# A change to a kernel

A Trainium2 kernel in Tile. Each change is traced through the code before it is run; then its result is given, and at the end why.

## The inputs

From the reference program:

~~~python
D_MODEL = 1024
BATCH = 1
SEQ = 1024
DEPTH = 1
N_MEM = 256
EPS = 1e-6
S5_WIDTH = D_MODEL // 2
S5_GROUP = 16
S5_GROUPS = S5_WIDTH // S5_GROUP
S5_STATE = 64
DT_MIN = 1e-3
DT_MAX = 1e-1
M_WIDTH = D_MODEL // 2
M_HEADS = 4
M_HEAD_DIM = M_WIDTH // M_HEADS
M_CONV = 4
M_CHUNK = 128
X_HEADS = 4
X_HEAD_DIM = D_MODEL // X_HEADS
D_FF = ((8 * D_MODEL // 3 + 255) // 256) * 256
FFN_CONV = 3
IN_WIDTHS = (S5_WIDTH, M_WIDTH, M_WIDTH, M_WIDTH, M_WIDTH, M_HEADS, M_HEADS, 2 * D_MODEL)
IN_WIDTH = sum(IN_WIDTHS)
kernel_name = "hybrid_s5_mlstm_gated_xattn_convffn"
~~~

The reference program's inputs, by name, type and shape:

~~~text
x: float32 [1, 1024, 1024]
mem: float32 [1, 256, 1024]
mix_norm_g: float32 [1, 1024]
w_in: float32 [1, 1024, 4616]
s5_lam_re: float32 [1, 32, 64]
s5_lam_im: float32 [1, 32, 64]
s5_b_re: float32 [1, 32, 64, 16]
s5_b_im: float32 [1, 32, 64, 16]
s5_c_re: float32 [1, 32, 16, 64]
s5_c_im: float32 [1, 32, 16, 64]
s5_d: float32 [1, 32, 16]
s5_log_dt: float32 [1, 32]
s5_w_glu: float32 [1, 512, 512]
s5_b_glu: float32 [1, 512]
m_conv_w: float32 [1, 4, 1024]
m_conv_b: float32 [1, 1024]
m_b_i: float32 [1, 4]
m_b_f: float32 [1, 4]
m_norm_g: float32 [1, 512]
w_br_s5: float32 [1, 512, 1024]
w_br_m: float32 [1, 512, 1024]
b_gate: float32 [1, 2048]
w_out: float32 [1, 1024, 1024]
x_norm_g: float32 [1, 1024]
mem_norm_g: float32 [1, 1024]
x_wq: float32 [1, 1024, 1024]
x_wkv: float32 [1, 1024, 2048]
x_wo: float32 [1, 1024, 1024]
f_norm_g: float32 [1, 1024]
f_w_up: float32 [1, 1024, 5632]
f_conv_w: float32 [1, 3, 5632]
f_conv_b: float32 [1, 5632]
f_w_down: float32 [1, 2816, 1024]
final_norm_g: float32 [1024]
~~~

## The kernel

This version passes the check below. Parts that the changes do not touch are left out, as marked.

~~~python
from contextlib import ExitStack
import functools
import math
import concourse.bass as bass
import concourse.tile as tile
from concourse import mybir
from concourse._compat import with_exitstack
from concourse.masks import make_identity
F32 = mybir.dt.float32
F32R = mybir.dt.float32r
I32 = mybir.dt.int32
AF = mybir.ActivationFunctionType
ALU = mybir.AluOpType
AX = mybir.AxisListType
PSUM = bass.MemoryType.PSUM
DRAM = bass.MemoryType.DRAM
P = 128
T = 1024
D = 1024
KD = D // P
NCH = T // P
EPS = 1e-6
MAGIC = 12582912.0
# ... lines 24 to 27 left out
DFF = 2816
NF = DFF // P
NH = 4
GROUPS = 32
CHG = 16
STATES = 64
BLK = 8
NBLK = T // BLK
PAIRS = GROUPS // 2
QP = 4
NS = 24
NV = 4
NR = 4
NZ = 6
NY = 18
NWARM = 8
ORDER = (
    "p0 r0 v0 p1 v1 g0 p2 r1 j0 m0 j1 m1 j2 m2 p3 s0 j3 m3 s1 s3 s2 y0 a0 a1 r2 a2 a3 r3 a4 y1 "
    "y2 y3 a5 a6 a7 "
).split()
QKV = (
    "k0 v0 q2 k1 v1 q3 k2 v2 k3 q4 v3 k4 v4 q5 k5 v5 v6 k6 v7 q6 k7 a0 a1 q7 "
).split()
COLS = {}
_at = 0
# ... lines 53 to 59 left out
NCOLS = _at
def _f32r(v):
    import numpy as np
    b = np.float32(v).view(np.uint32).astype(np.int64)
    b = (b + 0x800) & ~0xFFF
    return float(np.uint32(b).view(np.float32))
# ... lines 66 to 69 left out
def hybrid_layer(ctx: ExitStack, tc: tile.TileContext, a):
    nc = tc.nc
    cp = ctx.enter_context(tc.tile_pool(name="cp", bufs=1))
    sp = ctx.enter_context(tc.tile_pool(name="sp", bufs=1))
    wp = ctx.enter_context(tc.tile_pool(name="wp", bufs=2))
    sm = ctx.enter_context(tc.tile_pool(name="sm", bufs=1))
    pm = ctx.enter_context(tc.tile_pool(name="pm", bufs=1, space=PSUM))
    dr = ctx.enter_context(tc.tile_pool(name="dr", bufs=1, space=DRAM))
    seq = [0]
    def nm(s):
        seq[0] += 1
        return f"{s}_{seq[0]}"
    def S(dt=F32, shape=(P, T)):
        return sp.tile(list(shape), dt, tag="S", bufs=NS, name=nm("S"))
    def R(dt=F32):
        return sp.tile([P, T], dt, tag="R", bufs=NR, name=nm("R"))
    def Z(dt=F32):
        return sp.tile([P, T], dt, tag="Z", bufs=NZ, name=nm("Z"))
    def Y(dt=F32):
        return Yw(dt)[:, :512]
    def Yw(dt=F32):
        return sp.tile([P, 520], dt, tag="Y", bufs=NY, name=nm("Y"))
    def VV(dt=F32):
        return sp.tile([P, 1032], dt, tag="VV", bufs=NV, name=nm("VV"))
    def psM():
        return pm.tile([P, T], F32, tag="M", bufs=2, name=nm("M"))
    def psA():
        return pm.tile([P, 512], F32, tag="A", bufs=4, name=nm("A"))
    def small(shape, tag, bufs=1, dt=F32):
        return sm.tile(list(shape), dt, tag=tag, bufs=bufs, name=nm(tag))
    V, A, G, PE = nc.vector, nc.scalar, nc.gpsimd, nc.tensor
    cols = cp.tile([P, NCOLS], F32, name="cols")
    A.dma_start(out=cols[:, :KD], in_=a["cols"][:, :KD])
    A.dma_start(out=cols[:, KD:], in_=a["cols"][:, KD:])
    def col(name, i=0, n=1):
        o, _ = COLS[name]
        return cols[:, o + i : o + i + n]
    ident = cp.tile([P, P], F32, name="ident")
    make_identity(nc, ident)
    ones = cp.tile([P, 1], F32, name="ones")
    G.memset(ones, 1.0)
    mask = cp.tile([P, P], F32, name="mask")
# ... lines 112 to 114 left out
    ctab = cp.tile([P, NBLK], F32, name="ctab")
    G.iota(ctab, pattern=[[1, NBLK]], base=0, channel_multiplier=0,
           allow_small_or_imprecise_dtypes=True)
    delta = cp.tile([P, CHG], F32, name="delta")
    V.tensor_tensor(out=delta[0:32], in0=ident[0:32, 0:CHG], in1=ident[0:32, CHG : 2 * CHG], op=ALU.add)
    halfpi = cp.tile([P, 1], F32, name="halfpi")
    V.memset(halfpi, math.pi / 2)
    mhalf = cp.tile([P, 8], F32, name="mhalf")
    V.memset(mhalf, -0.5)
    warm = cp.tile([P, P], F32, name="warm")
# ... lines 125 to 128 left out
    class Halves:
        def __init__(self, tiles):
            self.tiles = tiles
        def __getitem__(self, key):
            w = key[1]
            i = w.start // 512
            return self.tiles[i][:, w.start - 512 * i : w.stop - 512 * i]
    def split(hi, lo, src, lo_eng=None):
        A.copy(out=hi, in_=src)
        (lo_eng or V).tensor_tensor(out=lo, in0=src, in1=hi.bitcast(F32), op=ALU.subtract)
    wcount = [0]
    low = [V, V]
    def load_w(src, shape, alloc=None):
        fw = shape[0] * shape[1]
        raw = wp.tile([P, T], F32, tag="WR", name=nm("WR"))[:, :fw]
        nc.sync.dma_start(out=raw.rearrange("p (k n) -> p k n", k=shape[0]), in_=src)
        if alloc is None:
            hi = wp.tile([P, T], F32R, tag="WH", name=nm("WH"))[:, :fw]
            lo = wp.tile([P, T], F32R, tag="WL", name=nm("WL"))[:, :fw]
        else:
            hi, lo = alloc(F32R)[:, :fw], alloc(F32R)[:, :fw]
        wcount[0] += 1
        split(hi, lo, raw, low[wcount[0] % 2])
        return (hi.rearrange("p (k n) -> p k n", k=shape[0]),
                lo.rearrange("p (k n) -> p k n", k=shape[0]))
    def gemm_part(ps, wk, xh, xl, width, first, last):
        wh, wl = wk
        spans = [(s, min(s + 512, width)) for s in range(0, width, 512)]
        for lhsT, rhs, is_first, is_last in ((wh, xh, True, False), (wh, xl, False, False), (wl, xh, False, True)):
            for s, e in spans:
                PE.matmul(ps[:, s:e], lhsT, rhs[:, s:e], start=first and is_first, stop=last and is_last)
    def ntile(src, xs, nk=KD, width=T):
        wh, wl = load_w(src, (nk, P))
        ps = psM()
        for k in range(nk):
            gemm_part(ps, (wh[:, k, :], wl[:, k, :]), xs[k][0], xs[k][1], width, k == 0, k == nk - 1)
        return ps
    def rstd_col(sq, n, out, more=(), alloc=None):
        ntt = out.shape[1]
        t = small([P, 8], "ms", 2)
        if more:
            pss = [psA() for _ in range(ntt)]
            for i, s_ in enumerate([sq[0], *more]):
                for j in range(ntt):
                    PE.matmul(pss[j][:, 0:1], s_[:, j * P : j * P + P], ones[:, 0:1], start=i == 0, stop=i == len(more))
            for j in range(ntt):
                V.tensor_scalar(out=t[:, j : j + 1], in0=pss[j][:, 0:1], scalar1=1.0 / n, scalar2=EPS, op0=ALU.mult, op1=ALU.add)
        else:
            ps = (alloc or psA)()
            for j in range(ntt):
                PE.matmul(ps[:, j : j + 1], sq[j // 4][:, (j % 4) * P : (j % 4) * P + P], ones[:, 0:1], start=True, stop=True)
            V.tensor_scalar(out=t[:, :ntt], in0=ps[:, :ntt], scalar1=1.0 / n, scalar2=EPS, op0=ALU.mult, op1=ALU.add)
        G.tensor_tensor(out=out, in0=t[:, :ntt], in1=mhalf[:, :ntt], op=ALU.pow)
    def bcast_col(cvec, halves):
        for i, ps in enumerate(halves):
            for j in range(4):
                PE.matmul(ps[:, j * P : (j + 1) * P], cvec[:, 4 * i + j : 4 * i + j + 1].broadcast_to([P, P]),
                          ident, start=True, stop=True)
    def rstd_bc(rcol, out):
        h = [psA(), psA()]
        bcast_col(rcol, h)
        for i in range(2):
            A.copy(out=out[:, 512 * i : 512 * i + 512], in_=h[i])
    def sq_acc(acc, x, first):
        if first:
            A.activation(out=acc, in_=x, func=AF.Square)
        else:
            t = Y()[:, : x.shape[1]]
            A.activation(out=t, in_=x, func=AF.Square)
            V.tensor_tensor(out=acc, in0=acc, in1=t, op=ALU.add)
    def scaled_split(x, g, hi, lo):
        A.activation(out=hi, in_=x, func=AF.Copy, scale=g)
        V.scalar_tensor_tensor(out=lo, in0=x, scalar=g, in1=hi.bitcast(F32), op0=ALU.mult, op1=ALU.subtract)
        return hi, lo
    v_tiles = [VV() for _ in range(4)]
    vt4 = [v.rearrange("p (c h d) -> p c h d", c=2, h=NH) for v in v_tiles]
    for v in vt4:
        G.memset(v[:, :, :, P : P + 1], 1.0)
    def vone(c, h):
        return vt4[c // 2][:, c % 2, h, :]
# ... lines 209 to 211 left out
    for k in range(KD):
        wh, wl = load_w(a["w_u"][k].unsqueeze(1), (1, 384))
        xr = R()
        xh, xl = S(F32R), S(F32R)
        hx.append((xh, xl))
        halves = [slice(0, 512), slice(512, T)]
        parts = [halves] if k else [[halves[0]], [halves[1]]]
        for p_ in parts:
            w = slice(p_[0].start, p_[-1].stop)
            nc.sync.dma_start(out=xr[:, w], in_=a["xT"][k][:, w])
            scaled_split(xr[:, w], col("mix_g", k), xh[:, w], xl[:, w])
        for i in range(2):
            sq_acc(sqs[i], xr[:, halves[i]], k == 0)
        for p_ in parts:
            for w_, x_, f, l in ((wh, xh, True, False), (wh, xl, False, False), (wl, xh, False, True)):
                for j in range(3):
                    for h in p_:
                        PE.matmul(pus[j][h.start // 512], w_[:, 0, j * P : (j + 1) * P], x_[:, h],
                                  start=k == 0 and f, stop=k == KD - 1 and l)
    r1 = cp.tile([P, 8], F32, name="r1")
    rb = R()
    Ud = dr.tile([GROUPS, CHG, BLK * NBLK], F32, name="Ud")
    Yd = dr.tile([4, P, T], F32, name="Yd")
    Kd = dr.tile([GROUPS, CHG, 7 * CHG + P], F32, name="Kd")
    for j in range(4):
        if j == 3:
            p3 = ntile(a["w_in"][0], hx)
            pus.append([p3[:, :512], p3[:, 512:]])
        u = R()
        uv = u.rearrange("p (s c) -> p c s", s=BLK)[:, :, ::-1]
        for i in range(2):
            uh = uv[:, 64 * i : 64 * i + 64]
            A.copy(out=uh, in_=pus[j][i].rearrange("p (c s) -> p c s", s=BLK))
            if j == 0 and i == 0:
                rstd_col(sqs, D, r1)
                rstd_bc(r1, rb)
# ... lines 248 to 267 left out
    def frac(dst, src, tmp):
        V.tensor_scalar(out=tmp, in0=src, scalar1=MAGIC, scalar2=-MAGIC, op0=ALU.add, op1=ALU.add)
        V.tensor_tensor(out=dst, in0=src, in1=tmp, op=ALU.subtract)
    def sincos(cos_out, sin_out, f, t1, t2):
        A.activation(out=t1, in_=f, func=AF.Sin, scale=math.pi)
        A.activation(out=t2, in_=f, func=AF.Abs)
        A.activation(out=t2, in_=t2, func=AF.Sin, scale=-math.pi, bias=halfpi)
        V.scalar_tensor_tensor(out=sin_out, in0=t1, scalar=2.0, in1=t2, op0=ALU.mult, op1=ALU.mult)
        V.tensor_tensor(out=t2, in0=t1, in1=t1, op=ALU.mult)
        V.tensor_scalar(out=cos_out, in0=t2, scalar1=-2.0, scalar2=1.0, op0=ALU.mult, op1=ALU.add)
    def cmul(e, re, im, ar, ai, br, bi, t1, t2):
        e.tensor_tensor(out=re, in0=ar, in1=br, op=ALU.mult)
        e.tensor_tensor(out=t1, in0=ai, in1=bi, op=ALU.mult)
        e.tensor_tensor(out=im, in0=ar, in1=bi, op=ALU.mult)
        e.tensor_tensor(out=t2, in0=ai, in1=br, op=ALU.mult)
        e.tensor_tensor(out=re, in0=re, in1=t1, op=ALU.subtract)
        e.tensor_tensor(out=im, in0=im, in1=t2, op=ALU.add)
    BC = S()
# ... lines 286 to 296 left out
    def tv(i, w=PAIRS):
        return tm[:, i * PAIRS : i * PAIRS + w]
# ... lines 299 to 315 left out
    for m in (1, BLK):
        fa, fb, fc, t_ = tv(3), tv(4), tv(5), tv(6)
        V.tensor_scalar_mul(fa, thf, TC1 * m)
        frac(fa, fa, t_)
        V.tensor_scalar_mul(fb, thf, TC2 * m)
        frac(fb, fb, t_)
        V.tensor_scalar_mul(fc, thl, TC1 * m)
        frac(fc, fc, t_)
        V.tensor_tensor(out=fb, in0=fb, in1=fc, op=ALU.add)
        V.scalar_tensor_tensor(out=fb, in0=thf, scalar=TC3 * m, in1=fb, op0=ALU.mult, op1=ALU.add)
        V.scalar_tensor_tensor(out=fb, in0=thl, scalar=TC2 * m, in1=fb, op0=ALU.mult, op1=ALU.add)
        if m == 1:
            V.tensor_tensor(out=f1, in0=fa, in1=fb, op=ALU.add)
            frac(f1, f1, t_)
        else:
            tr = small([P, PAIRS], "tr", 1, F32R)
# ... lines 332 to 372 left out
    def qv(t):
        return t.rearrange("p (q c) -> p q c", q=QP)
    def q4(t):
        return t.rearrange("p (q j h) -> p q j h", q=QP, j=BLK)
    def s5_params(qi):
        q0 = qi * QP
        def bco(x):
            return bcv[:, x, q0 : q0 + QP, :].unsqueeze(2).broadcast_to([P, QP, BLK, CHG])
        def pwo(x, j0):
            return pw[:, x, j0 : j0 + BLK, q0 : q0 + QP].rearrange("p j q -> p q j").unsqueeze(3).broadcast_to([P, QP, BLK, CHG])
        ab = [Y(), Y()]
        t_ = [Y(), Y()]
        hj = [t.rearrange("p (q h j) -> p q j h", q=QP, j=BLK) for t in (*ab, *t_)]
        cmul(V, hj[0], hj[1], bco(0), bco(1), pwo(0, 0), pwo(1, 0), hj[2], hj[3])
        abt = []
        for x in range(2):
            pt = psA()
            for q in range(QP):
                PE.transpose(pt[:, q * P : (q + 1) * P], qv(ab[x])[:, q], ident)
            t = Y()
            A.copy(out=t, in_=pt)
            abt.append(qv(t))
        ca = [Y(), Y()]
        t_ = [Y(), Y()]
        cmul(V, q4(ca[0]), q4(ca[1]), bco(2), bco(3), pwo(0, 1), pwo(2, 1), q4(t_[0]), q4(t_[1]))
        kk = Y()
        bd = kk[:, :256].rearrange("p (x q g h) -> p x q g h", x=2, q=QP, g=2)
        G.memset(kk[:, :256], 0.0)
        for x in range(2):
            for g in range(2):
                rows = slice(64 * g, 64 * g + 64)
                A.copy(out=bd[rows, x, :, g, :], in_=bcv[rows, x, q0 : q0 + QP, :])
        pk = psA()
# ... lines 406 to 420 left out
        for g in range(2):
            e = Y()
            for x in range(2):
                A.copy(out=e[64 * x : 64 * x + 64], in_=ca[x][64 * g : 64 * g + 64])
            es.append(qv(e))
        return abt, es
    def s5_run(qi, abt, es):
# ... lines 428 to 465 left out
        L = NBLK - 1
        sts = []
        for g in range(2):
            st = qv(Y())
            V.memset(st[:, :, 0:1], 0.0)
            rows = slice(64 * g, 64 * g + 64)
            V.tensor_tensor(out=st[0:64, :, 1:], in0=c1_[rows, :, :L], in1=c2_[rows, :, :L], op=ALU.subtract)
            V.tensor_tensor(out=st[64:128, :, 1:], in0=c3_[rows, :, :L], in1=c4_[rows, :, :L], op=ALU.add)
            sts.append(st)
        yt = [Y(), Y()]
        ytv = [t.rearrange("p (s q g h) -> p s q g h", s=4, q=QP, g=2) for t in yt]
# ... lines 477 to 487 left out
        for i in range(2):
            pt = psA()
            for s in range(4):
                PE.transpose(pt[:, s * P : (s + 1) * P], ytv[i][:, s].rearrange("p q g h -> p (q g h)"), ident)
            A.copy(out=yv[:, 4 * i : 4 * i + 4], in_=pt.rearrange("p (s c) -> p s c", s=4))
        nc.sync.dma_start(out=Yd[qi], in_=y)
    gate_if = small([P, 2, NH, NCH], "gate_if")
    KG = ((0, 3), (3, 6), (6, 8))
    def v_half(half):
        wv = []
        for k0, k1 in KG:
            n_ = (k1 - k0) * 260
            raw = wp.tile([P, T], F32, tag="WR", name=nm("WR"))[:, :n_]
            nc.sync.dma_start(out=raw.rearrange("p (k n) -> p k n", n=260), in_=a["w_v"][half, k0:k1].rearrange("k p n -> p k n"))
            hi, lo = S(F32R)[:, :n_], S(F32R)[:, :n_]
            split(hi, lo, raw)
            for k in range(k0, k1):
                wv.append((hi[:, (k - k0) * 260 : (k - k0 + 1) * 260], lo[:, (k - k0) * 260 : (k - k0 + 1) * 260]))
        for tt in range(NCH):
            ps = psM()[:, :260]
            tok = slice(tt * P, tt * P + P)
            for k in range(KD):
                wh, wl = wv[k]
# ... lines 511 to 513 left out
                PE.matmul(ps, xl, wh, start=False, stop=k == KD - 1)
            A.activation(out=vt4[tt // 2][:, tt % 2, 2 * half : 2 * half + 2, :P], in_=ps[:, :256].rearrange("p (h d) -> p h d", h=2),
                         func=AF.Copy, scale=r1[:, tt : tt + 1])
            A.activation(out=gate_if[:, half, :, tt], in_=ps[:, 256:260], func=AF.Copy, scale=r1[:, tt : tt + 1])
    gcol = small([P, 3, 32], "gcol")
    decay = small([P, 32], "decay")
    Rd = dr.tile([2, 32, P], F32, name="Rd")
    DSC = P ** -0.5
    def gate_rows():
        gr = S()
        def row(i):
            return gr[0:32, i * P : (i + 1) * P]
        pg = psA()
        for x in range(2):
            PE.transpose(pg[0:32, x * P : (x + 1) * P], gate_if[:, x].rearrange("p h c -> p (h c)"), ident)
        ig, xf, ls, bcum, aa_, cmax, Mx, tmpr = [row(i) for i in range(8)]
        bi, bf = col("b_i")[0:32], col("b_f")[0:32]
# ... lines 531 to 544 left out
        for i in range(2):
            PE.matmul(pg2[0:1, 32 * i : 32 * i + 32], gm[0:32, i : i + 1], ident[0:32, 0:32], start=True, stop=True)
        mr = S()[:, : 192].rearrange("p (x c) -> p x c", x=6)
        V.tensor_copy(out=mr[0:1, 0:2, :].rearrange("p x c -> p (x c)"), in_=pg2[0:1, 0:64])
        for h in range(NH):
            hs = slice(8 * h, 8 * h + 8)
            V.tensor_tensor_scan(out=mr[0:1, 2, hs], data0=mr[0:1, 0, hs], data1=mr[0:1, 1, hs], initial=0.0,
                                 op0=ALU.add, op1=ALU.max)
        V.memset(mr[0:1, 3, :], 0.0)
        mnv = mr[0:1, 2, :].rearrange("p (h c) -> p h c", h=NH)
        mpv = mr[0:1, 3, :].rearrange("p (h c) -> p h c", h=NH)
        V.tensor_copy(out=mpv[:, :, 1:], in_=mnv[:, :, : NCH - 1])
        V.tensor_tensor(out=mr[0:1, 4, :], in0=mr[0:1, 0, :], in1=mr[0:1, 3, :], op=ALU.add)
        V.tensor_tensor(out=mr[0:1, 4, :], in0=mr[0:1, 4, :], in1=mr[0:1, 2, :], op=ALU.subtract)
# ... lines 559 to 575 left out
        pg4 = psA()
        for i, r_ in enumerate((aa_, ls, ig)):
            PE.transpose(pg4[:, 32 * i : 32 * i + 32], r_, ident[0:32, 0:32])
        V.tensor_copy(out=gcol[:, 0:2].rearrange("p x c -> p (x c)"), in_=pg4[:, 0:64])
        V.tensor_scalar_mul(gcol[:, 2], pg4[:, 64:96], DSC)
    def proj_head(h):
        qk = []
        for i in range(2):
# ... lines 584 to 591 left out
            A.activation(out=acc, in_=acc, func=AF.Silu)
            qk.append(acc)
        ps = ntile(a["w_in"][9 + h], hx)
        so = S()
# ... lines 596 to 598 left out
    def mlstm_head(h, qt, kt, so):
        c8 = slice(8 * h, 8 * h + 8)
        dm, qw = [], []
        for i in range(2):
            d_, q_ = Y(), Y()
            dm.append(d_)
            qw.append(q_)
            c4 = slice(8 * h + 4 * i, 8 * h + 4 * i + 4)
            nc.sync.dma_start(out=d_, in_=Rd[0, c4].rearrange("c t -> (c t)").partition_broadcast(P))
            nc.sync.dma_start(out=q_, in_=Rd[1, c4].rearrange("c t -> (c t)").partition_broadcast(P))
# ... lines 609 to 614 left out
        for i in range(2):
            pt = psA()
            for c in range(4):
                PE.transpose(pt[:, c * P : (c + 1) * P], kt[:, (4 * i + c) * P : (4 * i + c + 1) * P], ident)
            V.tensor_tensor(out=qv(kw[i]), in0=qv(pt),
                            in1=gcol[:, 2, 8 * h + 4 * i : 8 * h + 4 * i + 4].unsqueeze(2).broadcast_to([P, 4, P]), op=ALU.mult)
        def ch(t, c):
            return t[c // 4][:, (c % 4) * P : (c % 4) * P + P]
        def cst(c):
            return Cs[c // 4][:, c % 4, :]
        for c0 in range(0, NCH - 1, 3):
            pc = psA()
            cr = range(c0, min(c0 + 3, NCH - 1))
            for c in cr:
                PE.matmul(pc[:, (c - c0) * 129 : (c - c0 + 1) * 129], ch(kw, c), vone(c, h), start=True, stop=True)
# ... lines 630 to 636 left out
        for i in range(2):
            pq = psA()
            for c in range(4 * i, 4 * i + 4):
                cs_ = slice(c * P, c * P + P)
                PE.matmul(pq[:, (c % 4) * P : (c % 4) * P + P], kt[:, cs_], qt[:, cs_], start=True, stop=True)
            V.scalar_tensor_tensor(out=dm[i], in0=pq, scalar=DSC, in1=dm[i], op0=ALU.mult, op1=ALU.mult)
        sot = [Y(), Y()]
        for i in range(2):
            pt = psA()
            for c in range(4):
                PE.transpose(pt[:, c * P : (c + 1) * P], so[:, (4 * i + c) * P : (4 * i + c + 1) * P], ident)
            A.copy(out=sot[i], in_=pt)
        dc = small([P, 4, NCH], "dc", 2)
        for c0 in range(0, NCH, 2):
            pq = psA()[:, :258].rearrange("p (c d) -> p c d", c=2)
            for c in (c0, c0 + 1):
# ... lines 653 to 669 left out
        for i in range(2):
            V.tensor_tensor(out=qv(sot[i]), in0=qv(sot[i]), in1=dc[:, 3, 4 * i : 4 * i + 4].unsqueeze(2).broadcast_to([P, 4, P]), op=ALU.mult)
            pt = psA()
            for c in range(4):
                PE.transpose(pt[:, c * P : (c + 1) * P], ch(sot, 4 * i + c), ident)
            A.activation(out=ymt[i], in_=pt, func=AF.Copy, scale=col("m_g", h))
        return ymt
    def gate_tile(i, n):
        ps = ntile(a["w_in"][13 + 8 * i + n], hx)
        gt = R()
        V.tensor_tensor(out=gt, in0=ps, in1=rb, op=ALU.mult)
        A.activation(out=gt, in_=gt, func=AF.Sigmoid, bias=col("b_gate", 8 * i + n))
        return gt
    merged, mgs = [], []
    def merge_tile(i, n, ys, gt=None):
        gt = gt or gate_tile(i, n)
        pb = ntile(a["w_br"][i, n], ys, nk=4)
        if i == 1:
            merged.append([Y(), Y()])
            for j in range(2):
                hs = slice(512 * j, 512 * j + 512)
                V.tensor_tensor(out=merged[n][j], in0=gt[:, hs], in1=pb[:, hs], op=ALU.mult)
            return
        hi, lo = S(F32R) if n < 4 else Z(F32R), Halves([Y(F32R), Y(F32R)])
        for j in range(2):
            hs = slice(512 * j, 512 * j + 512)
            m_ = merged[n][j]
            V.tensor_tensor(out=gt[:, hs], in0=gt[:, hs], in1=pb[:, hs], op=ALU.mult)
            V.tensor_tensor(out=m_, in0=m_, in1=gt[:, hs], op=ALU.add)
            split(hi[:, hs], lo[:, hs], m_)
        mgs.append((hi, lo))
    prm, hp, ym, ymf, ysp = {}, {}, {}, {}, {}
    def ym_split(h):
        hi, lo = S(F32R), S(F32R)
        for i in range(2):
            hs = slice(512 * i, 512 * i + 512)
            split(hi[:, hs], lo[:, hs], ymf[h][i])
        ym[h] = (hi, lo)
    def y_load(j):
        y = Z()
        nc.sync.dma_start(out=y, in_=Yd[j])
        A.activation(out=y, in_=y, func=AF.Gelu_apprx_tanh)
        hi, lo = (VV(F32R)[:, :T], VV(F32R)[:, :T]) if j < 2 else (S(F32R), S(F32R))
        split(hi, lo, y)
        ysp[j] = (hi, lo, y)
    for step in ORDER:
# ... lines 716 to 737 left out
    for j in range(4):
        ps = ntile(a["w_glu"][j], ysp, nk=4)
        hi, lo = (S(F32R), S(F32R)) if j < 2 else (VV(F32R)[:, :T], VV(F32R)[:, :T])
        for i in range(2):
            hs = slice(512 * i, 512 * i + 512)
            A.activation(out=ps[:, hs], in_=ps[:, hs], func=AF.Sigmoid, bias=col("b_glu", j))
            y_ = ysp[j][2][:, hs]
            V.tensor_tensor(out=y_, in0=y_, in1=ps[:, hs], op=ALU.mult)
            split(hi[:, hs], lo[:, hs], y_)
        y2.append((hi, lo))
    early.append(gate_tile(0, 1))
    for n in range(KD):
        merge_tile(0, n, y2, early[n] if n < 2 else None)
    X1d = dr.tile([KD, P, T], F32, name="X1d")
    def resid(ws, xs, x_of, g_name, alloc):
# ... lines 753 to 755 left out
        for n in range(KD):
# ... lines 757 to 759 left out
            for j in range(2):
                hs = slice(512 * j, 512 * j + 512)
                xj = xt[:, hs]
                V.tensor_tensor(out=xj, in0=xj, in1=ps[:, hs], op=ALU.add)
# ... lines 764 to 770 left out
            A.dma_start(out=X1d[n], in_=xt)
            xg_.append((hi, lo))
        return xg_, sq
    def x_load(n):
        t = S()
        A.dma_start(out=t, in_=a["xT"][n])
        return t
    x1g, sq1 = resid(a["w_out"], mgs, x_load, "x_g",
                     lambda n: (VV(F32R)[:, :T], VV(F32R)[:, :T]) if n < 2 else (S(F32R), S(F32R)))
    NM = 256
    mhv = []
    mzt = Z()
    msq = [mzt[:, :512]]
    mt_ = mzt[:, 512:]
    for i in range(2):
        mr_ = Z()
        A.dma_start(out=mr_.rearrange("p (k m) -> p k m", k=4), in_=a["memT"][i])
        mh_, ml_ = S(F32R), S(F32R)
        for k4 in range(4):
            w = slice(k4 * NM, (k4 + 1) * NM)
            scaled_split(mr_[:, w], col("mem_g", 4 * i + k4), mh_[:, w], ml_[:, w])
            if i == 0 and k4 == 0:
                A.activation(out=msq[0][:, :NM], in_=mr_[:, w], func=AF.Square)
            else:
                A.activation(out=mt_[:, :NM], in_=mr_[:, w], func=AF.Square)
                V.tensor_tensor(out=msq[0][:, :NM], in0=msq[0][:, :NM], in1=mt_[:, :NM], op=ALU.add)
            mhv.append((mh_[:, w], ml_[:, w]))
    rm = cp.tile([P, 2], F32, name="rm")
    r2 = cp.tile([P, 8], F32, name="r2")
    rmb = cp.tile([P, NM], F32, name="rmb")
    Kt = [(R(F32R), Z(F32R)), (R(F32R), Z(F32R))]
    kv_k = [[t[:, (n % 4) * NM : (n % 4) * NM + NM] for t in Kt[n // 4]] for n in range(KD)]
    qx = []
    def q_tile(n):
        ps = ntile(a["w_q"][n], x1g)
        q0 = S(F32R)
        q_ = [(q0[:, :512], q0[:, 512:]), (Y(F32R), Y(F32R))]
        for j in range(2):
            split(*q_[j], ps[:, 512 * j : 512 * j + 512])
        qx.append(q_)
    def k_tile(n):
        ps = ntile(a["w_k"][n], mhv, width=NM)
        kf = Y()[:, :NM]
        V.tensor_tensor(out=kf, in0=ps[:, :NM], in1=rmb, op=ALU.mult)
        split(*kv_k[n], kf)
    def v_step(pv, k):
        wh, wl = load_w(a["w_vv"][k].unsqueeze(1), (1, D))
        for m in range(2):
            ms = slice(m * P, m * P + P)
            mh_, ml_ = mhv[k][0][:, ms], mhv[k][1][:, ms]
            for lhsT, rhs, f, l in ((mh_, wh, True, False), (mh_, wl, False, False), (ml_, wh, False, True)):
                for j in range(2):
                    PE.matmul(pv[2 * m + j], lhsT, rhs[:, 0, 512 * j : 512 * j + 512], start=k == 0 and f, stop=k == KD - 1 and l)
    low[:] = [V, V]
    q_tile(0)
    q_tile(1)
    rstd_col(msq, D, rm)
    rstd_col(sq1, D, r2)
    pmb = psA()
    for j in range(2):
        PE.matmul(pmb[:, j * P : (j + 1) * P], rm[:, j : j + 1].broadcast_to([P, P]), ident, start=True, stop=True)
    A.copy(out=rmb, in_=pmb[:, :NM])
    r2s = cp.tile([P, 8], F32, name="r2s")
    V.tensor_scalar_mul(r2s, r2, 256.0 ** -0.5)
    r2n = cp.tile([P, 8], F32, name="r2n")
    V.tensor_scalar_mul(r2n, r2, -(256.0 ** -0.5))
    pes = {}
    def att_probs(t0, h):
        ps = psA()
        for i in range(2):
            tok = slice((t0 + i) % 4 * P, ((t0 + i) % 4 + 1) * P)
            for d in range(2):
                (qh, ql), (kh, kl) = qx[2 * h + d][t0 // 4], kv_k[2 * h + d]
                for lhsT, rhs, f, l in ((qh, kh, d == 0, False), (qh, kl, False, False), (ql, kh, False, d == 1)):
                    PE.matmul(ps[:, i * NM : (i + 1) * NM], lhsT[:, tok], rhs, start=f, stop=l)
        mx = small([P, 4, 2], "mx", 3)
        V.reduce_max(out=mx[:, 0], in_=ps.rearrange("p (i m) -> p i m", i=2), axis=AX.X)
        V.tensor_tensor(out=mx[:, 1], in0=mx[:, 0], in1=r2n[:, t0 : t0 + 2], op=ALU.mult)
        pe = wp.tile([P, T], F32, tag="WR", name=nm("WR"))[:, :512] if h % 2 and (t0 or h > 2) else Y()
        for i in range(2):
            A.activation(out=pe[:, i * NM : (i + 1) * NM], in_=ps[:, i * NM : (i + 1) * NM], func=AF.Exp,
                         scale=r2s[:, t0 + i : t0 + i + 1], bias=mx[:, 1, i : i + 1], accum_out=mx[:, 2, i : i + 1])
        V.reciprocal(out=mx[:, 3], in_=mx[:, 2])
        pev = pe.rearrange("p (i m) -> p i m", i=2)
        V.tensor_tensor(out=pev, in0=pev, in1=mx[:, 3].unsqueeze(2).broadcast_to([P, 2, NM]), op=ALU.mult)
        return pe
    pv = [psA() for _ in range(4)]
    for step in QKV:
        n = int(step[1])
        if step[0] == "k":
            k_tile(n)
        elif step[0] == "q":
            q_tile(n)
        elif step[0] == "a":
            pes[n] = att_probs(0, n)
        else:
            v_step(pv, n)
        if step == "v7":
            Vt = [(R(F32R), R(F32R)), (Z(F32R), Z(F32R))]
            for m in range(2):
                for j in range(2):
                    js = slice(512 * j, 512 * j + 512)
                    scaled_split(pv[2 * m + j], rm[:, m : m + 1], Vt[m][0][:, js], Vt[m][1][:, js])
    oT = [(S(F32R), S(F32R)) for n in range(KD)]
    def att_turn(pe):
        pt = psA()
        for m in range(2):
            for i in range(2):
                PE.transpose(pt[:, (2 * m + i) * P : (2 * m + i + 1) * P], pe[:, i * NM + m * P : i * NM + (m + 1) * P], ident)
        pT = VV(F32R)
        ph, pl = pT[:, :512], pT[:, 512:1024]
        split(ph, pl, pt)
        return ph, pl
    def att_values(t0, h, ph, pl):
        w = slice(t0 * P, (t0 + 2) * P)
        po = psA()
        for d in range(2):
            o = po[:, d * NM : (d + 1) * NM]
            ns = slice((2 * h + d) * P, (2 * h + d + 1) * P)
            for m in range(2):
                ms = slice(m * NM, (m + 1) * NM)
                for lhsT, rhs, f, l in ((Vt[m][0], ph, m == 0, False), (Vt[m][0], pl, False, False), (Vt[m][1], ph, False, m == 1)):
                    PE.matmul(o, lhsT[:, ns], rhs[:, ms], start=f, stop=l)
            split(oT[2 * h + d][0][:, w], oT[2 * h + d][1][:, w], o)
    X2d = dr.tile([KD, P, T], F32, name="X2d")
    Gd = dr.tile([NF, P, T], F32, name="Gd")
    Cd = dr.tile([4, P, T], F32, name="Cd")
    H = H0, H1 = slice(0, 512), slice(512, T)
    r3 = cp.tile([P, 8], F32, name="r3")
    x2sq = Z()
    low[:] = [V, V]
    ow, x1 = [], []
    def x1_load(n):
        if n < KD:
            t = S()
            nc.sync.dma_start(out=t, in_=X1d[n])
            x1.append(t)
    def o_load(n):
        ow.append(load_w(a["w_o"][n % KD], (KD, P)))
    def o_tile(half, n):
        hs = H[half]
        wh, wl = ow.pop(0)
        ps = psA() if half else psM()[:, H0]
        for k in range(KD):
            gemm_part(ps, (wh[:, k, :], wl[:, k, :]), oT[k][0][:, hs], oT[k][1][:, hs], 512, k == 0, k == KD - 1)
        xj = x1[n][:, hs]
        V.tensor_tensor(out=xj, in0=xj, in1=ps, op=ALU.add)
        if n == 0:
            A.activation(out=x2sq[:, hs], in_=xj, func=AF.Square)
        else:
            t = Z()[:, H0]
            A.activation(out=t, in_=xj, func=AF.Square)
            V.tensor_tensor(out=x2sq[:, hs], in0=x2sq[:, hs], in1=t, op=ALU.add)
        A.dma_start(out=X2d[n][:, hs], in_=xj)
    def o_norm(half):
        rc = r3[:, 4 * half : 4 * half + 4]
        rstd_col([x2sq[:, H[half]]], D, rc, alloc=psM)
        pb = psM()[:, H0]
        bcast_col(rc, [pb])
        return pb
    def normed(n, half, pb):
        xj = x1[n][:, H[half]]
        V.scalar_tensor_tensor(out=xj, in0=xj, scalar=col("f_g", n), in1=pb, op0=ALU.mult, op1=ALU.mult)
        return xj
    X = {p: [None] * 4 for p in range(1, 8)}
    def put(p, i, f, alloc):
        t = alloc(F32R)
        X[p][i] = hi, lo = t[:, H0], t[:, H1]
        split(hi, lo, f)
    NE, HOLD = 8, 4
    wslot = [6]
    class Pair:
        BANK = {1: 0, 2: 0, 6: 1, 7: 2, 4: 2, 5: 3, 3: 3}
        FRESH = (1, 5, 6, 7)
        def __init__(self, f):
            self.f, self.w, self.banks, self.src, self.n = f, {}, {}, {}, 0
            self.ra = self.rb = None
        def load(self, both):
            r0 = wp.tile([P, T], F32, tag="WR", name=nm("WR"))
            nc.sync.dma_start(out=r0, in_=a["w_up"][self.f, :, :T])
            a11, a12 = r0[:, H0], r0[:, H1]
            self.src = {1: a11, 2: a12}
            if not both:
                return
            if HOLD <= self.f < NE:
                self.ra = Z()
                nc.sync.dma_start(out=self.ra, in_=Cd[self.f - HOLD])
            if self.f < NE:
                a21, a22 = Y(), Y()
                for i, t in enumerate((a21, a22)):
                    nc.sync.dma_start(out=t, in_=a["w_up"][self.f, :, T + 512 * i : T + 512 * i + 512])
            else:
                r1 = S()
                nc.sync.dma_start(out=r1, in_=a["w_up"][self.f, :, T:])
                a21, a22 = r1[:, H0], r1[:, H1]
            s1, s2, s3, s4 = [Y() for _ in range(4)]
            V.tensor_tensor(out=s1, in0=a21, in1=a22, op=ALU.add)
            V.tensor_tensor(out=s2, in0=s1, in1=a11, op=ALU.subtract)
            V.tensor_tensor(out=s3, in0=a11, in1=a21, op=ALU.subtract)
            V.tensor_tensor(out=s4, in0=a12, in1=s2, op=ALU.subtract)
            self.src = {1: a11, 2: a12, 3: s4, 4: a22, 5: s1, 6: s2, 7: s3}
        def weights(self, p):
            k = wslot[0] = (wslot[0] + 1) % 7
            if k in (1, 3, 5):
                hi, lo = Y(F32R), Y(F32R)
            else:
                w = wp.tile([P, T], F32R, tag="WH" if k in (0, 4) else "WL", name=nm("W2"))
                hi, lo = w[:, H0], w[:, H1]
            split(hi, lo, self.src[p])
            self.w[p] = (hi, lo)
        def bank(self, i):
            if i not in self.banks:
                if i in (1, 2):
                    m = psM()
                    self.banks[1], self.banks[2] = m[:, H0], m[:, H1]
                else:
                    self.banks[i] = psA()
            return self.banks[i]
        def product(self, p):
            ps = self.bank(self.BANK[p])
            wh, wl = self.w.pop(p)
            for i in range(4):
                c = slice(i * P, (i + 1) * P)
                xh, xl = X[p][i]
                for lhsT, rhs, f, l in ((wh, xh, p in self.FRESH and i == 0, False), (wh, xl, False, False), (wl, xh, False, i == 3)):
                    PE.matmul(ps, lhsT[:, c], rhs, start=f, stop=l, skip_group_check=True)
            if p == 1:
                self.ra = Z()
            elif p == 7:
                self.rb = S() if self.f < NE else Z()
            ra, rb = self.ra, self.rb
            if p == 1:
                A.copy(out=ra[:, H1], in_=ps)
            elif p == 2:
                A.copy(out=ra[:, H0], in_=ps)
                if HOLD <= self.f < NE:
                    A.dma_start(out=Cd[self.f - HOLD], in_=ra)
            elif p == 7:
                V.tensor_tensor(out=rb[:, H0], in0=ra[:, H1], in1=ps, op=ALU.add)
            else:
                out, in0 = {6: (ra[:, H1], ra[:, H1]), 5: (rb and rb[:, H1], rb and rb[:, H0]), 4: (rb and rb[:, H0], ra[:, H1]),
                            3: (ra[:, H1], ra[:, H1])}[p]
                V.tensor_tensor(out=out, in0=in0, in1=ps, op=ALU.add)
        def conv(self, raw, ct):
            acc = S()
            A.activation(out=acc, in_=raw, func=AF.Identity, scale=col("fcw", 3 * ct + 2), bias=col("fcb", ct))
            for d_ in range(1, 3):
                V.scalar_tensor_tensor(out=acc[:, d_:], in0=raw[:, : T - d_], scalar=col("fcw", 3 * ct + 2 - d_),
                                       in1=acc[:, d_:], op0=ALU.mult, op1=ALU.add)
            return acc
        def finish(self):
            ga = self.conv(self.ra, self.f)
            A.activation(out=ga, in_=ga, func=AF.Gelu_apprx_tanh)
            gb = self.conv(self.rb, NF + self.f)
            V.tensor_tensor(out=gb, in0=ga, in1=gb, op=ALU.mult)
            nc.sync.dma_start(out=Gd[self.f], in_=gb)
    FCH = 2
    def hidden(fs, alloc):
        gs = []
        for f in fs:
            g = alloc()
            nc.sync.dma_start(out=g, in_=Gd[f])
            hi, lo = S(F32R), S(F32R)
            split(hi, lo, g)
            gs.append((hi, lo))
        return gs
    def load_down(fs, alloc):
        return [load_w(a["w_down"][f].unsqueeze(1), (1, T), alloc) for f in fs]
    chunks = [list(range(f, f + FCH)) for f in range(0, NF - 2 * FCH, FCH)]
    pairs = [Pair(f) for f in range(NF)]
    jobs = [(f + i, p) for f in range(0, NE, 2) for p in (1, 2) for i in range(2)]
    jobs += [(f, p) for f in range(NF) for p in ((1, 6, 7, 5, 2, 4, 3) if f >= NE else (6, 7, 5, 4, 3))]
    def weights(k):
        if k < len(jobs):
            f, p = jobs[k]
            if p not in pairs[f].src:
                pairs[f].load(k >= 2 * NE)
            pairs[f].weights(p)
    units = [(t0, h) for t0 in range(0, NCH, 2) for h in range(4)]
    turned = None
    for u in range(len(units)):
        t_ = att_turn(pes.pop(u))
        if u + 2 < len(units):
            pes[u + 2] = att_probs(*units[u + 2])
        if u:
            att_values(*units[u - 1], *turned)
        turned = t_
        if u == 6:
            o_load(0)
            x1_load(0)
            x1_load(1)
        if u >= 8:
            o_load(u - 7)
            x1_load(u - 6)
            o_tile(0, u - 8)
    att_values(*units[-1], *turned)
    for n in range(KD):
        if n < KD - 1:
            o_load(n + 1)
        o_tile(1, n)
        if n == 1:
            pb = o_norm(0)
        if 1 <= n < 7:
            for m in ((), (0,), (1, 2), (3, 4), (5,), (6,), (7,))[n]:
                put(1 + m % 2, m // 2, normed(m, 0, pb), R if m % 2 else VV)
        if n == KD - 2:
            for k in range(3):
                weights(k)
    for k in range(3, 7):
        weights(k)
    pb = o_norm(1)
    def up_job(k):
        f, p = jobs[k]
        pr = pairs[f]
        if k >= 2 * NE:
            if pr.n == 3 and f:
                pairs[f - 1].finish()
            pr.n += 1
        pr.product(p)
    for k in range(2 * NE):
        up_job(k)
        if k + 7 < 2 * NE:
            weights(k + 7)
    t2s = []
    for i in range(4):
        xe, xo = x1[2 * i], x1[2 * i + 1]
        b12, b22 = normed(2 * i, 1, pb), normed(2 * i + 1, 1, pb)
        V.tensor_tensor(out=xe[:, H0], in0=b12, in1=xe[:, H0], op=ALU.subtract)
        t2 = Y()
        V.tensor_tensor(out=t2, in0=b22, in1=xe[:, H0], op=ALU.subtract)
        put(6, i, t2, S)
        t2s.append(t2)
    for k in range(2 * NE, 2 * NE + 2):
        weights(k)
    for i in range(4):
        xe, xo = x1[2 * i], x1[2 * i + 1]
        V.tensor_tensor(out=xe[:, H1], in0=xo[:, H1], in1=xe[:, H1], op=ALU.subtract)
        put(7, i, xe[:, H1], S)
    for i in range(4):
        put(5, i, x1[2 * i][:, H0], S)
    for k in range(2 * NE + 2, 2 * NE + 7):
        weights(k)
    for i in range(4):
        xo = x1[2 * i + 1]
        V.tensor_tensor(out=xo[:, H0], in0=xo[:, H0], in1=t2s[i], op=ALU.subtract)
        put(4, i, xo[:, H0], S)
    for i in range(4):
        put(3, i, x1[2 * i + 1][:, H1], S)
    for k in range(2 * NE, len(jobs)):
        if jobs[k] == (NF - 1, 1):
            nxt = hidden(chunks[0], S), load_down(chunks[0], None)
            x2 = [VV()[:, :T] if n < 4 else R() for n in range(KD)]
            for n in range(KD):
                nc.sync.dma_start(out=x2[n], in_=X2d[n])
        up_job(k)
        weights(k + 7)
    def downs(ws, gs):
        for n in range(KD):
            if n % 2:
                ps = [psA(), psA()]
            else:
                m = psM()
                ps = [m[:, H0], m[:, H1]]
            cs_ = slice(n * P, (n + 1) * P)
            for i, ((wh, wl), (gh, gl)) in enumerate(zip(ws, gs)):
                for lhsT, rhs, f, l in ((wh, gh, i == 0, False), (wh, gl, False, False), (wl, gh, False, i == len(ws) - 1)):
                    for h, w in ((0, H0), (1, H1)):
                        PE.matmul(ps[h], lhsT[:, 0, cs_], rhs[:, w], start=f, stop=l)
            for h, w in ((0, H0), (1, H1)):
                V.tensor_tensor(out=x2[n][:, w], in0=x2[n][:, w], in1=ps[h], op=ALU.add)
    last = list(range(NF - 2 * FCH, NF))
    for c, fs in enumerate(chunks):
        gs, ws = nxt
        if c + 1 < len(chunks):
            nxt = hidden(chunks[c + 1], Z), load_down(chunks[c + 1], S if c % 2 == 0 else None)
        else:
# ... lines 1147 to 1152 left out
    r4 = cp.tile([P, 8], F32, name="r4")
    def down_part(ps, n, w, fs, first, last):
        cs_ = slice(n * P, (n + 1) * P)
        for i in fs:
            gemm_part(ps, (ws[i][0][:, 0, cs_], ws[i][1][:, 0, cs_]), gs[i][0][:, w], gs[i][1][:, w], w.stop - w.start,
                      first and i == fs[0], last and i == fs[-1])
    def span_sum(si, t0, t1, between):
        w, nt = slice(t0, t1), t1 - t0
        sq, more = Z(), []
        pss = {}
# ... lines 1163 to 1171 left out
        for n in range(KD):
            if n == 4 and between is not None:
                between()
            if si == 0:
# ... lines 1176 to 1184 left out
            else:
                t = Y()[:, :nt]
                A.activation(out=t, in_=xh_, func=AF.Square)
                if si == 2 and n > 4:
                    more.append(t)
                else:
                    (G if si < 1 else V).tensor_tensor(out=sq[:, :nt], in0=sq[:, :nt], in1=t, op=ALU.add)
        return sq, more
    def span_norm(on_pool, t0, t1, sq, more):
        w, nt = slice(t0, t1), t1 - t0
        rc = r4[:, t0 // P : t1 // P]
        rstd_col([sq], D, rc, more)
        pb = psA()
        for j in range(nt // P):
            PE.matmul(pb[:, j * P : (j + 1) * P], rc[:, j : j + 1].broadcast_to([P, P]), ident, start=True, stop=True)
        rs = Y()[:, :nt]
        A.copy(out=rs, in_=pb[:, :nt])
# ... lines 1202 to 1211 left out
    ONP = ((1, 2, 4, 5, 7), (1, 4, 6), (1, 4, 7))
    norm = None
    for si, sp_ in enumerate(((0, 512), (512, 768), (768, 1024))):
        sums = span_sum(si, *sp_, norm)
        norm = functools.partial(span_norm, ONP[si], *sp_, *sums)
# ... lines 1217 to 1219 left out
    def c(v):
        return np.ascontiguousarray(v)
    def chan(v):
        return np.asarray(v).reshape(-1, P).T
    w_in = np.asarray(inp["w_in"])[0]
    def ntiles(w):
        k, n = w.shape
        return c(w.reshape(k // P, P, n // P, P).transpose(2, 1, 0, 3))
# ... lines 1228 to 1246 left out
    def pairs(v):
        v = np.asarray(v)[0]
        return v.reshape(PAIRS, 2, STATES, *v.shape[2:]).transpose(1, 2, 0, *range(3, v.ndim + 1)).reshape(P, -1)
# ... lines 1250 to 1268 left out
def build(shapes):
    import concourse.bacc as bacc
    nc = bacc.Bacc("TRN2", target_bir_lowering=False, num_devices=1, dynamic_dma_scratch_size=2048)
    a = {}
    for n, s in shapes.items():
        a[n] = nc.dram_tensor(f"in_{n}_dram", s, F32, kind="ExternalInput").ap()
    a["out"] = nc.dram_tensor("out_0_dram", (KD, P, T), F32, kind="ExternalOutput").ap()
    with tile.TileContext(nc, schedule_with_timeline_sim=True) as tc:
        hybrid_layer(tc, a)
    return nc
def kernel(**inputs):
    import numpy as np
    from concourse.bass_utils import run_bass_kernel_spmd
    o = _layout(inputs)
    nc = build({n: v.shape for n, v in o.items()})
    r = run_bass_kernel_spmd(nc, [{f"in_{n}_dram": v for n, v in o.items()}], core_ids=[0])
    out = r.results[0]["out_0_dram"]
    return np.ascontiguousarray(out.reshape(D, T).T).reshape(1, T, D)
~~~

## The check

Each version is built for the chip and then run in the instruction-level simulator with its race detector on. The run must end, and the outputs must be finite and agree with the reference within bounds. A version can fail by a data race, a semaphore race, a deadlock, NaN or inf, wrong values, a read of memory that it has not written, or a refusal by the build. The simulator fills memory that was never written with NaN and refuses most reads of bytes that still belong to an earlier tile. Tile gives a tile its slot at its first write; tiles of one tag take their slots in the order in which the code first writes them, while other ready work may be reordered; a deadlock over slots is found when the kernel is built.

## Change 1, to the kernel above

~~~diff
--- before.py
+++ after.py
@@ -846,7 +846,7 @@
         mx = small([P, 4, 2], "mx", 3)
         V.reduce_max(out=mx[:, 0], in_=ps.rearrange("p (i m) -> p i m", i=2), axis=AX.X)
         V.tensor_tensor(out=mx[:, 1], in0=mx[:, 0], in1=r2n[:, t0 : t0 + 2], op=ALU.mult)
-        pe = wp.tile([P, T], F32, tag="WR", name=nm("WR"))[:, :512] if h % 2 and (t0 or h > 2) else Y()
+        pe = wp.tile([P, T], F32, tag="WR", name=nm("WR"))[:, :512] if h % 2 and t0 < 4 else Y()
         for i in range(2):
             A.activation(out=pe[:, i * NM : (i + 1) * NM], in_=ps[:, i * NM : (i + 1) * NM], func=AF.Exp,
                          scale=r2s[:, t0 + i : t0 + i + 1], bias=mx[:, 1, i : i + 1], accum_out=mx[:, 2, i : i + 1])
@@ -862,7 +862,7 @@
         elif step[0] == "q":
             q_tile(n)
         elif step[0] == "a":
-            pes[n] = att_probs(0, n)
+            pes.setdefault(0, []).append(att_probs(2 * n, 0))
         else:
             v_step(pv, n)
         if step == "v7":
@@ -873,25 +873,24 @@
                     scaled_split(pv[2 * m + j], rm[:, m : m + 1], Vt[m][0][:, js], Vt[m][1][:, js])
     oT = [(S(F32R), S(F32R)) for n in range(KD)]
     def att_turn(pe):
-        pt = psA()
+        out = []
         for m in range(2):
-            for i in range(2):
-                PE.transpose(pt[:, (2 * m + i) * P : (2 * m + i + 1) * P], pe[:, i * NM + m * P : i * NM + (m + 1) * P], ident)
-        pT = VV(F32R)
-        ph, pl = pT[:, :512], pT[:, 512:1024]
-        split(ph, pl, pt)
-        return ph, pl
-    def att_values(t0, h, ph, pl):
-        w = slice(t0 * P, (t0 + 2) * P)
-        po = psA()
-        for d in range(2):
-            o = po[:, d * NM : (d + 1) * NM]
-            ns = slice((2 * h + d) * P, (2 * h + d + 1) * P)
-            for m in range(2):
-                ms = slice(m * NM, (m + 1) * NM)
+            pt = psA()
+            for i in range(4):
+                PE.transpose(pt[:, i * P : (i + 1) * P], pe[i // 2][:, i % 2 * NM + m * P : i % 2 * NM + (m + 1) * P], ident)
+            pT = VV(F32R)
+            split(pT[:, :512], pT[:, 512:1024], pt)
+            out.append((pT[:, :512], pT[:, 512:1024]))
+        return out
+    def att_values(half, h, probs):
+        w = slice(512 * half, 512 * half + 512)
+        for n in (2 * h, 2 * h + 1):
+            po = psA()
+            ns = slice(n * P, (n + 1) * P)
+            for m, (ph, pl) in enumerate(probs):
                 for lhsT, rhs, f, l in ((Vt[m][0], ph, m == 0, False), (Vt[m][0], pl, False, False), (Vt[m][1], ph, False, m == 1)):
-                    PE.matmul(o, lhsT[:, ns], rhs[:, ms], start=f, stop=l)
-            split(oT[2 * h + d][0][:, w], oT[2 * h + d][1][:, w], o)
+                    PE.matmul(po, lhsT[:, ns], rhs, start=f, stop=l)
+            split(oT[n][0][:, w], oT[n][1][:, w], po)
     X2d = dr.tile([KD, P, T], F32, name="X2d")
     Gd = dr.tile([NF, P, T], F32, name="Gd")
     Cd = dr.tile([4, P, T], F32, name="Cd")
@@ -1046,24 +1045,30 @@
             if p not in pairs[f].src:
                 pairs[f].load(k >= 2 * NE)
             pairs[f].weights(p)
-    units = [(t0, h) for t0 in range(0, NCH, 2) for h in range(4)]
+    units = [(half, h) for half in range(2) for h in range(4)]
+    def probs(u, i):
+        if u < len(units):
+            pes.setdefault(u, []).append(att_probs(4 * units[u][0] + 2 * i, units[u][1]))
+    def first_half(n):
+        if n >= 0:
+            o_load(n + 1)
+            x1_load(n + 2)
+            o_tile(0, n)
     turned = None
     for u in range(len(units)):
-        t_ = att_turn(pes.pop(u))
-        if u + 2 < len(units):
-            pes[u + 2] = att_probs(*units[u + 2])
-        if u:
-            att_values(*units[u - 1], *turned)
-        turned = t_
-        if u == 6:
+        if u == 4:
             o_load(0)
             x1_load(0)
             x1_load(1)
-        if u >= 8:
-            o_load(u - 7)
-            x1_load(u - 6)
-            o_tile(0, u - 8)
-    att_values(*units[-1], *turned)
+        probs(u + 1, 0)
+        t_ = att_turn(pes.pop(u))
+        first_half(2 * (u - 4))
+        probs(u + 1, 1)
+        if u:
+            att_values(*units[u - 1], turned)
+        turned = t_
+        first_half(2 * (u - 4) + 1 if u >= 4 else -1)
+    att_values(*units[-1], turned)
     for n in range(KD):
         if n < KD - 1:
             o_load(n + 1)
~~~

### Trace

1. The diff, hunk by hunk.
 - `att_probs`: the tile `pe` takes tag WR (2 slots) when `h % 2 and t0 < 4`, otherwise tag Y (18 slots).
 - QKV loop: `a0`, `a1` now make `att_probs(0, 0)` and `att_probs(2, 0)`, appended to the list `pes[0]`.
 - `att_turn`: takes two `pe` tiles; two A banks and two VV tiles (4 slots) per unit.
 - `att_values`: covers a half of 512 columns; one A bank per `n`; writes `oT[n]` (tag S, 24 slots).
 - Unit loop: 8 units `(half, h)`; new helpers `probs` and `first_half`; the o_tile work of the first half moves to `u >= 4`, placed around `att_turn`, `probs` and `att_values`.

2. Tag Y. Each `q_tile` holds `(Y(F32R), Y(F32R))`, so eight of them hold 16. `a0` and `a1` have h = 0, so both take Y, and after `q7` the total is 18 of 18. At u=0 `probs(1, 0)` has h=1, t0=0 and takes WR; `att_turn(pes.pop(0))` then frees two Y. At u=1 `probs(2, 0)` and `probs(2, 1)` have h=2 and take those two. At u=2, unit 3 takes WR. At u=3, unit 4 (t0 = 4 and 6, h=0) takes two Y freed by `att_turn` of unit 2. Those two calls are the last readers of `qx[0][1]` and `qx[1][1]`, so four Y come free. At u=4, unit 5 has h=1, t0=4 and takes Y: 12 + 2 + 2 = 16. The Y count closes.

3. Tag WR. Unit 1 holds both slots until `att_turn` at u=1, and unit 3 holds both from u=2 until `att_turn` at u=3. No `load_w` stands between these allocations and their readers: the first new one is `o_load(0)` at u=4. Can a `pe` wait for a load that waits for it? The printed order gives no such pair, so this closes.

4. Tag VV. One unit takes two tiles. At u, the pair of unit u-1 is still held by `turned`, and the new pair makes four of four. `att_values(*units[u - 1], turned)` then reads and frees the older pair before the next `att_turn`. `x1g` held the four VV tiles before, with its last reader in `q7`. This fits exactly.

5. Index shapes. `i % 2 * NM + m * P` parses as `(i % 2) * NM + m * P`; for i=3, m=1 it is 256 + 128 to 512, inside a 512-wide `pe`, with `pe[1]` for tokens 2 and 3. The transposes fill `pt` at 128-column steps, so `ph` is keys by 512 tokens. `att_values` runs six matmuls of N=512 into one 2 KiB bank, with `f` only on the first and `l` only on the last. The Trainium skill's PSUM page allows up to 512 fp32 per bank. Operand shapes hold. `probs` as a parameter name in `att_values` only shadows locally.

6. Token ranges: `4 * units[u][0] + 2 * i` gives t0 = 0, 2 for half 0 and 4, 6 for half 1. `r2n[:, t0 : t0 + 2]` reaches at most 8. `qx[...][t0 // 4]` selects the right half. This closes.

7. Who writes `oT` before `o_tile` reads it? The writer is `split(oT[n][0][:, w], oT[n][1][:, w], po)` for `n in (2 * h, 2 * h + 1)`. By trips:
 - u=0: `if u:` is false, nothing is written.
 - u=1: unit 0 = (0,0), writes `oT[0]`, `oT[1]`, columns 0..511.
 - u=2: unit 1, writes `oT[2]`, `oT[3]`.
 - u=3: unit 2, writes `oT[4]`, `oT[5]`.
 - u=4: unit 3 = (0,3), writes `oT[6]`, `oT[7]`.
 The reader is `o_tile(0, n)`: `for k in range(KD): gemm_part(ps, ..., oT[k][0][:, hs], oT[k][1][:, hs], ...)` with `hs = H[0]`. It needs all eight `oT[k]` in columns 0..511.

8. Order inside u=4. The statements run: `o_load(0)`, `x1_load(0)`, `x1_load(1)`; `probs(5, 0)`; `t_ = att_turn(pes.pop(4))`; `first_half(2 * (u - 4))`, which is `first_half(0)`; `probs(5, 1)`; then `att_values(*units[3], turned)`. `first_half(0)` passes its guard `if n >= 0` and calls `o_tile(0, 0)`. So does `o_tile(0, 0)` come before the writer of `oT[6]` and `oT[7]`? Yes: at that statement only `oT[0]` to `oT[5]` have been written. The matmuls at k=6 and k=7 take `oT[6]` and `oT[7]`, tiles created by `oT = [(S(F32R), S(F32R)) for n in range(KD)]` and never yet written.

9. Can reordering rescue it? Dependences follow the code order: a read with no earlier write has no producer to wait for, and the later `split` becomes a write after that read. The scheduler cannot turn the later write into the source of the read. A slot comes with the first write, and these tiles have none at that point, so the operand has no valid data behind it. The replaced code did not have this: at its u=8 it ran `att_values(*units[7], ...)` first and only then `o_tile(0, 0)`, so the same read had its writer before it.

10. Is the defect confined to one trip? At u=4 the second call `first_half(1)` stands after `att_values`, so `oT[6]` and `oT[7]` exist by then. Trips u=5 to 7 give n = 2 to 7, all after. Only `o_tile(0, 0)` is premature, but it runs on every build.

11. Remaining places. Tag S: qx's eight S halves have their last reader in `probs(3, 1)` at u=2, so at u=4 there are 12 oT tiles, plus `x1` 0 to 2, then four more oT tiles, then `x1` 3 to 7: 24 in all. `o_load(8)` uses `n % KD` = 0 and feeds `o_tile(1, 0)`; `x1_load(8)` and `x1_load(9)` are stopped by `if n < KD`. `ow.pop(0)` stays paired with its loads. `load_w` is printed in full where this needs it.

12. Weighing. Steps 2 to 6 and 11 leave no fault. Step 8 leaves one that is certain on every schedule: `o_tile(0, 0)` at u=4 reads the first halves of `oT[6]` and `oT[7]` before `att_values(*units[3], turned)` writes them. The likely report is a read of a tile that was never written, or of bytes that still belong to an earlier S tile. A refusal while building, or a deadlock over the slotless tile, is a lesser possibility, since how the builder treats a tile read before its first write is not shown by the printed lines.

Verdict before the run: it reads memory that it has not written, or goes out of bounds (chance of passing: 2 in 100).

### Result

The version read memory that it had not written, or went out of bounds.

~~~text
RuntimeError: Attempt to read data for sbuf tensor S_943_6606 (id: 757) accessed memory that's potentially conflicting with
  - S_768_5456 (line 83, id: 603)
~~~

## Trying a fix

Step 8 found this fault. `S_943_6606` is an S tile read without its own data while the bytes still count as those of `S_768_5456`; it is likely a half of `oT[6]` or `oT[7]`, read in `o_tile(0, 0)`. The repair must put unit 3's `att_values` ahead of `first_half(0)`.

~~~diff
--- before.py
+++ after.py
@@ -1063,9 +1063,9 @@
         probs(u + 1, 0)
         t_ = att_turn(pes.pop(u))
-        first_half(2 * (u - 4))
-        probs(u + 1, 1)
         if u:
             att_values(*units[u - 1], turned)
         turned = t_
+        first_half(2 * (u - 4))
+        probs(u + 1, 1)
         first_half(2 * (u - 4) + 1 if u >= 4 else -1)
     att_values(*units[-1], turned)
~~~

All eight `oT` pairs have their first 512 columns written before `o_tile(0, 0)`, and the work stays interleaved. Tag S at u=4 holds 12 `oT` tiles, `x1` 0 and 1, four more `oT` tiles, then `x1` 2: 19 of 24, rising to 24. VV still peaks at four, and the older pair is freed sooner. Y and WR counts keep their values. What remains is a slot deadlock or race that the first fault hid, which looks unlikely. Chance of passing: 87 in 100.

The patched version passed the check.

The run confirms that unit 3's `att_values` before `first_half(0)` clears the fault, and that the forecast's residual deadlock or race does not show; the patched version was not run on a chip. The patch cures the fault. It gives up `o_tile` work between `att_turn` and `att_values` at `u` = 5 to 7 too, where the order was sound. Delaying each even tile until after `probs(u + 1, 1)` and `att_values` would by the code also put the writer before the read.

## Why change 1 failed

The rule comes from the code's order and the stated check: a read needs an earlier write. In the kernel before the change, `att_values(*units[u - 1], *turned)` at `u = 8` preceded `o_tile(0, 0)`. A chip (not run) would also be harmed: nothing makes those matmuls wait for the later split, so tile 0 of the output projection would use stale data.

The trace in hindsight. Step 8 decided it, and step 10 correctly confines the fault to one trip. The counts of steps 2, 4 and 11 hold when recounted: 18 Y tiles after `q7`, four VV tiles, and 24 S tiles. The failing run settles step 12's open doubt: the build neither refused the kernel nor found a deadlock over the unwritten tile, and the simulator caught the read as one of bytes that may still belong to another S tile. The patched version passed with the same slots, which bears those counts out. Steps 2, 3 and 11 rest on printed lines; so does step 4, except that `x1g` takes its VV tiles through the `alloc` passed to `resid`, whose call of it is left out.

To carry over. When a pipelined loop is regrouped into larger units and a consumer is moved earlier within a trip, list for its first trip every tile it reads over its whole contraction, and find the statement that writes the last of them before it.
